# A change to a kernel

A Trainium2 kernel in Tile. Each change is traced through the code before it is run; then its result is given, and at the end why.

## The inputs

From the reference program:

~~~python
D_MODEL = 1024
BATCH = 1
SEQ = 256
DEPTH = 2
CHUNK = 64
Q_BLOCK = 128
NORM_EPS = 1e-6
NEG_INF = -1e30
N_EVEN = (DEPTH + 1) // 2
N_ODD = DEPTH // 2
RWKV_HEAD_DIM = 64
RWKV_WIDTH = D_MODEL // 2
RWKV_HEADS = RWKV_WIDTH // RWKV_HEAD_DIM
DECAY_LORA = 64
ICLR_LORA = 64
GATE_LORA = 160
RWKV_GN_EPS = 1e-5 * RWKV_HEAD_DIM
RWKV_SPLITS = (RWKV_WIDTH, 2 * RWKV_WIDTH, 3 * RWKV_WIDTH,
               3 * RWKV_WIDTH + DECAY_LORA, 3 * RWKV_WIDTH + DECAY_LORA + ICLR_LORA)
RWKV_COLS = 3 * RWKV_WIDTH + DECAY_LORA + ICLR_LORA + GATE_LORA
S5_WIDTH = D_MODEL - RWKV_WIDTH
S5_GROUP = 16
S5_GROUPS = S5_WIDTH // S5_GROUP
S5_STATE = 64
S5_DT_MIN = 1e-3
S5_DT_MAX = 1e-1
IN_COLS = RWKV_COLS + S5_WIDTH
MIX_WIDTH = RWKV_WIDTH + S5_WIDTH
DIFF_HEAD_DIM = 64
DIFF_V_DIM = 2 * DIFF_HEAD_DIM
DIFF_HEADS = D_MODEL // DIFF_V_DIM
DIFF_WIDTH = DIFF_HEADS * DIFF_V_DIM
MEM_LEN = 256
MEM_HEADS = 4
MEM_HEAD_DIM = D_MODEL // MEM_HEADS
D_FF = 2816
N_EXPERTS = 8
TOP_K = 2
~~~

## The kernel

This version passes the check below. Parts that the changes do not touch are left out, as marked.

~~~python
import math
from contextlib import ExitStack
import concourse.bass as bass
import concourse.tile as tile
from concourse import mybir
from concourse._compat import with_exitstack
F32 = mybir.dt.float32
F32R = mybir.dt.float32r
I32 = mybir.dt.int32
AF = mybir.ActivationFunctionType
ALU = mybir.AluOpType
AX = mybir.AxisListType
PSUM = bass.MemoryType.PSUM
D = 1024
T = 256
# ... lines 16 to 21 left out
MAGIC = 1.5 * 2 ** 23
GELU_C = math.sqrt(2.0 / math.pi)
# ... lines 24 to 36 left out
NCOLS = _at
def _layout(spec):
    d, at = {}, 0
    for name, n in spec:
        d[name] = (at, at + n)
        at += n
# ... lines 43 to 49 stand in the diff
    dbg = dbg or {}
    def pool(name, bufs, **kw):
        return ctx.enter_context(tc.tile_pool(name=name, bufs=bufs, **kw))
    const = pool("const", 1)
    sm = pool("sm", 3)
    W = {}
    def scoped(cx, name, bufs, **kw):
        return cx.enter_context(tc.tile_pool(name=name, bufs=bufs, reuse_waits="tile", **kw))
    def weight_pools(cx, raw, split, per=4):
        W["per"] = per
        W["raw"] = scoped(cx, "rawp", raw)
        W["spl"] = scoped(cx, "wp", split)
    ps_fl = pool("ps_fl", 2, space=PSUM)
    cst = const.tile([128, NCONST], F32, name="cst")
    cols = const.tile([128, NCOLS], F32, name="cols")
    def C(name):
        lo, hi = CONST[name]
        return cst[:, lo:hi]
    def col(name, i=0):
        lo, hi = COLS[name]
        return cols[:, lo + i:lo + i + 1]
    ident = C("ident")
    mhalf = const.tile([128, 32], F32, name="mhalf")
    nc.gpsimd.memset(mhalf, -0.5)
    def bcast_row(ap_row, n):
        return bass.AP(tensor=ap_row.tensor, offset=ap_row.offset, ap=[[0, 128], [1, n]])
    def chunks(src, nk=8, cw=512):
        per = W["per"]
        for r in range(0, nk, per):
            raw = W["raw"].tile([128, per * cw], F32, name="raw", tag="raw")
# ... lines 80 to 91 left out
        nc.tensor.matmul(out, lhsT=lt[1], rhs=r[0], start=False, stop=stop, **kw)
    def mm(out, lt, r, start=True, stop=True, **kw):
        nc.tensor.matmul(out, lhsT=lt, rhs=r, start=start, stop=stop, **kw)
    def rsqrt_small(dst, src, n, scale, eps, sm=sm):
# ... lines 96 to 105 stand in the diff
        return hn
    def transpose_split(src, dh, dl, c0, b, psp, tag, n=8):
        for g in range(0, n, 4):
            pt = psp.tile([128, 4, 128], F32, name="pt", tag=tag)
            for c in range(4):
                nc.tensor.transpose(pt[:, c], src[:, (g + c) * 128:(g + c + 1) * 128], ident)
            s = slice(c0 + g, c0 + g + 4)
            t = slice(b * 128, (b + 1) * 128)
            nc.scalar.activation(dh[:, s, t], pt, AF.Copy)
            nc.vector.tensor_tensor(dl[:, s, t], pt, dh[:, s, t], op=ALU.subtract)
# ... lines 116 to 127 stand in the diff
            p = [psp.tile([128, 512], F32, name="pm", tag=tag) for b in range(2)]
            for k, wh, wl in chunks(wsrc[n]):
                for b in range(2):
                    t = slice(b * 128, (b + 1) * 128)
                    mm3(p[b], (xt[0][:, k, t], xt[1][:, k, t]), (wh, wl), k == 0, k == 7)
            for b in range(2):
                evac(n, b, p[b])
    f2 = "p a b -> p (a b)"
    def bc(x, n):
        return x[:, None, :].to_broadcast([128, n, x.shape[1]])
    cright = ExitStack()
# ... lines 139 to 145 stand in the diff
    hk = scoped(cx, "hk", 1)
# ... lines 147 to 166 stand in the diff
    def feat_linear(src, groups, cw=512):
        for k, wh, wl in chunks(src, 8, cw):
            for p, m0, width, first in groups:
                mm3(p, (wh[:, m0:m0 + width], wl[:, m0:m0 + width]), (xt[0][:, k], xt[1][:, k]),
                    k == 0 and first, k == 7, skip_group_check=True)
    n16 = [0]
    def p16():
        n16[0] += 1
        return s5.tile([128, 16], F32, name=f"s5c{n16[0]}")
    def c16(name):
        lo, hi = COLS[name]
        return cols[:, lo:hi]
    gts, gstt, gtt = nc.gpsimd.tensor_scalar, nc.vector.scalar_tensor_tensor, nc.gpsimd.tensor_tensor
    rho, fr, fh, fl = [p16() for _ in range(4)]
# ... lines 181 to 187 stand in the diff
            n[0] += 1
            return sp.tile([128, 16], F32, name=f"s5t{n[0]}")
        dt, lr, th, tnh, nr, rr, sn_, cs_, cq, ra = [p16() for _ in range(10)]
        nc.gpsimd.memset(halfpi, math.pi / 2)
        nc.scalar.activation(dt, c16("log_dt"), AF.Exp)
        gtt(lr, c16("lam_re"), dt, op=ALU.mult)
        gtt(th, c16("lam_im"), dt, op=ALU.mult)
        nc.scalar.activation(rho, lr, AF.Exp)
        nc.scalar.activation(tnh, lr, AF.Tanh, scale=0.5)
        gts(nr, th, 1.0 / TWO_PI, MAGIC, op0=ALU.mult, op1=ALU.add)
        gts(nr, nr, MAGIC, None, op0=ALU.subtract)
# ... lines 199 to 202 left out
        gts(fh, fr, 1536.0, 1536.0, op0=ALU.add, op1=ALU.subtract)
# ... lines 204 to 208 left out
        nc.scalar.activation(cs_, rr, AF.Sin, scale=0.5)
        gtt(cq, cs_, cs_, op=ALU.mult)
# ... lines 211 to 214 left out
        gstt(e1, tnh, 2.0, den, op0=ALU.mult, op1=ALU.mult)
        gstt(mr, cq, 1.0, e1, op0=ALU.add, op1=ALU.mult)
        gtt(mr, mr, cq, op=ALU.add)
        gtt(mi, rho, sn_, op=ALU.mult)
        d2, cr, ci, tq = [p16() for _ in range(4)]
        lre, lim = c16("lam_re"), c16("lam_im")
        gtt(den, lre, lre, op=ALU.mult)
        gtt(d2, lim, lim, op=ALU.mult)
        gtt(den, den, d2, op=ALU.add)
        nc.vector.reciprocal(den, den)
        for dst, x, y_, op in ((cr, mr, mi, ALU.add), (ci, mi, mr, ALU.subtract)):
            gtt(dst, x, lre, op=ALU.mult)
            gtt(tq, y_, lim, op=ALU.mult)
# ... lines 228 to 234 stand in the diff
        b16 = lambda v: v[:, :, None].to_broadcast([128, 16, 16])
        gtt(x1, scw[:, 0], b16(cr), op=ALU.mult)
        gtt(x2, scw[:, 1], b16(ci), op=ALU.mult)
        for o in (0, 1):
            s = slice(o * 64, o * 64 + 64)
            gtt(cpad[s, 0, :, o * 16:o * 16 + 16], x1[s], x2[s], op=ALU.subtract)
        gtt(x1, scw[:, 0], b16(ci), op=ALU.mult)
        gtt(x2, scw[:, 1], b16(cr), op=ALU.mult)
        for o in (0, 1):
            s = slice(o * 64, o * 64 + 64)
# ... lines 245 to 253 stand in the diff
            nc.sync.dma_start(raw, src[:, r * 512:(r + 2) * 512])
            for j in range(2):
                wh = fwp.tile([128, 512], F32R, name="fwh", tag="fwh")
                wl = fwp.tile([128, 512], F32R, name="fwl", tag="fwl")
                rv = raw[:, j * 512:(j + 1) * 512]
                if gain is None:
                    nc.scalar.activation(wh, rv, AF.Copy)
                    nc.vector.tensor_tensor(wl, rv, wh, op=ALU.subtract)
                else:
                    g = col(gain, r + j)
                    nc.scalar.activation(wh, rv, AF.Copy, scale=g)
                    nc.vector.scalar_tensor_tensor(wl, rv, g, wh, op0=ALU.mult, op1=ALU.subtract)
                yield r + j, wh, wl
    kdr = [tc.dram_tile([4, 128, 512], F32, name=f"kdr{l}") for l in range(2)]
    vdr = [tc.dram_tile([4, 128, 512], F32, name=f"vdr{l}") for l in range(2)]
    mth = fkp.tile([128, 8, T], F32R, name="mth")
# ... lines 270 to 277 stand in the diff
                s1 = ss if i == 0 else smf.tile([128, 1], F32, name="ssb", tag="ssb")
                nc.scalar.activation(kx, mem[:, i * 512:(i + 1) * 512], AF.Square, accum_out=s1)
            nc.gpsimd.tensor_tensor(ss, ss, s1, op=ALU.add)
            rs = smf.tile([128, 1], F32, name="rs", tag="rs")
            rsqrt_small(rs, ss, 1, 1.0 / D, EPS, smf)
            nc.vector.tensor_scalar(mem, mem, rs, None, op0=ALU.mult)
            transpose_split(mem, mth, mtl, 0, b, ps_fl, "fl")
    def memory_kv(l):
# ... lines 286 to 289 left out
        for n in range(4):
# ... lines 291 to 295 left out
            for b in range(2):
# ... lines 297 to 305 left out
                rs = smf.tile([128, 2], F32, name="rsk", tag="ss2")
                rsqrt_small(rs, ss, 2, 1.0 / 256, EPS, smf)
                for j in range(2):
                    js = slice(j * 256, j * 256 + 256)
                    nc.scalar.activation(kx[:, js], p[b][:, js], AF.Copy, scale=rs[:, j:j + 1])
                pt = ps_fl.tile([128, 2, 2, 128], F32, name="ptf", tag="fl")
                for c in range(4):
                    nc.tensor.transpose(pt[:, c // 2, c % 2], kx[:, c * 128:(c + 1) * 128], ident)
                kx2 = fs2.tile([128, 2, 2, 128], F32, name="kx2", tag="kx")
# ... lines 315 to 336 stand in the diff
    bgc = COLS["b_glu"][0]
    nc.vector.tensor_scalar(hcol[:, 8:12], cols[:, bgc:bgc + 4], 0.5, None, op0=ALU.mult)
    rksel = rk.tile([128, 4, 2], F32, name="rksel")
    nc.gpsimd.memset(rksel, 0.0)
    rkc = COLS["r_k"][0]
# ... lines 342 to 347 stand in the diff
    feat_linear(a["hy_m"], ((p[0][:, 0:T], 0, 128, True), (p[0][:, T:], 128, 128, False),
                            (p[1][:32, 0:T], 256, 32, True)), 288)
    nc.scalar.activation(zm[:, 0:2, 1:], p[0].rearrange("p (a b) -> p a b", a=2), AF.Copy)
    nc.scalar.activation(zm[:32, 2, 1:], p[1][:32, 0:T], AF.Copy)
    def project(n):
        z = zp.tile([128, 4, T + 1], F32, name="z", tag="z")
        nc.gpsimd.memset(z[:, :, 0:1], 0.0)
        p = [ps_mm.tile([128, 2, T], F32, name="pm", tag="mm") for _ in range(2)]
        feat_linear(a["hy"][n], [(p[m // 2][:, m % 2], m * 128, 128, m % 2 == 0) for m in range(4)])
        for m2 in range(2):
            nc.scalar.activation(z[:, 2 * m2:2 * m2 + 2, 1:], p[m2], AF.Copy)
        return z
    def w4(name, tag="w4"):
        return wk.tile([128, 4, T], F32, name=name, tag=tag)
    def shift(z, mu, name):
        r = w4(name)
        nc.gpsimd.tensor_tensor(r, z[:, :, 0:T], z[:, :, 1:], op=ALU.subtract)
# ... lines 365 to 372 stand in the diff
        nc.vector.scalar_tensor_tensor(zr[:width, i], zr[:width, i], col(mu)[:width], zm[:width, i, 1:],
                                       op0=ALU.mult, op1=ALU.add)
    nc.scalar.activation(zr[0:64, 0], zr[0:64, 0], AF.Tanh)
    sg = rp.tile([128, 2, T], F32, name="sg")
    for i, width in ((1, 128), (2, 32)):
        nc.scalar.activation(sg[:width, i - 1], zr[:width, i], AF.Tanh, scale=0.5)
        nc.vector.tensor_scalar(sg[:width, i - 1], sg[:width, i - 1], 0.5, 0.5, op0=ALU.mult, op1=ALU.add)
    gt = rk.tile([128, 2, 512], F32, name="gt")
    for b in range(2):
        tb = slice(b * 128, (b + 1) * 128)
        pg = ps_mm.tile([128, 512], F32, name="pm", tag="mm")
# ... lines 384 to 388 left out
    for br, dst in ((0, lw), (1, av)):
        s = slice(br * 64, br * 64 + 64)
        for m2 in range(2):
            p = ps_mm.tile([128, 2, T], F32, name="pm", tag="mm")
# ... lines 393 to 395 left out
            for j in range(2):
                m = 2 * m2 + j
                nc.scalar.activation(dst[:, m], p[:, j], AF.Tanh, scale=0.5,
                                     bias=hcol[:, br * 4 + m:br * 4 + m + 1])
# ... lines 400 to 405 left out
    nc.vector.tensor_tensor_scan(cs.rearrange(f2), rst.rearrange(f2), lw.rearrange(f2), 0.0, op0=ALU.mult, op1=ALU.add)
# ... lines 407 to 412 left out
    nc.scalar.activation(en, cs, AF.Exp, scale=-1.0)
    k = shift(project(0), "mu_k", "k")
    kk = w4("kk")
    for m in range(4):
# ... lines 417 to 435 stand in the diff
        for j in range(2):
            mm(p[:, j], sel8[0:8, 2 * m2 + j], rst_)
        s = slice(2 * m2, 2 * m2 + 2)
        nc.vector.tensor_tensor(kk[:, s], kk[:, s], p, op=ALU.mult)
    bt = rk.tile([128, 4, T], F32, name="bt")
# ... lines 441 to 457 left out
        for p_ in range(4):
# ... lines 459 to 462 left out
    def tokmajor(src, name):
        d = rk.tile([128, 2, 512], F32, name=name)
        for b in range(2):
            p = ps_tr.tile([128, 4, 128], F32, name="pt", tag="tr")
            for m in range(4):
                nc.tensor.transpose(p[:, m], src[:, m, b * 128:(b + 1) * 128], ident)
            nc.scalar.activation(d[:, b], p.rearrange(f2), AF.Copy)
        return d
# ... lines 471 to 496 stand in the diff
    bd32 = H("bd32").rearrange("p (a c) -> p a c", a=4)
    bd64 = H("bd64").rearrange("p (a c) -> p a c", a=2)
    hs = lambda hd: slice(hd * 64, hd * 64 + 64)
    def head_matrices(b, q, xs0, os0):
# ... lines 501 to 507 stand in the diff
            hd = 4 * q + j
            p_, o = hd // 2, (hd % 2) * 64
            s = slice(o, o + 64)
            p = ps(4, 128)
            mm(p[:, 0], ar[s, p_, 0, tb], bt[s, p_, tb])
            mm(p[:, 1], bt[s, p_, tb], ar[s, p_, 1, tb])
            mm(p[:, 2:4], kt[s, p_, tb], ar[s, p_, :, tb])
# ... lines 515 to 517 left out
        for i, dst in ((0, xs0), (1, os0)):
# ... lines 519 to 521 left out
            nc.scalar.activation(dst[:, q * 256:(q + 1) * 256], p, AF.Copy)
        yield
        w, yd = H("eye32")[:, None, :].to_broadcast([128, 4, 32]), None
        for l in range(5):
            p = ps(4, 32)
            for j in range(4):
                mm(p[:, j], n2[:, j, 0], w[:, j])
# ... lines 529 to 543 stand in the diff
            yield
            p = ps(4, 128)
            for j in range(4):
                nc.tensor.transpose(p[:, j], wd[:, j].rearrange(f2), ident)
            yd = un.tile([128, 4, 128], F32, name="yd", tag="yd")
            nc.scalar.activation(yd, p, AF.Copy)
            yield
        w64 = un.tile([128, 4, 2, 32], F32, name="w64", tag="w64")
        nc.vector.tensor_tensor(w64, w[:, :, None, :].to_broadcast([128, 4, 2, 32]),
                                bd64[:, None].to_broadcast([128, 4, 2, 32]), op=ALU.mult)
# ... lines 554 to 560 stand in the diff
        for j in range(4):
            mm(p[:, j], yd[:, j], q64[:, j])
# ... lines 563 to 582 stand in the diff
        for c in range(2):
            step = 2 * b + c
# ... lines 585 to 611 stand in the diff
            step = 2 * b + c
            rows = slice(c * 64, c * 64 + 64)
            if step:
                for p_ in range(4):
                    mm(po[rows, p_ * 128:p_ * 128 + 128], ar[:, p_, 1, step * 64:step * 64 + 64], states[step][:, p_],
# ... lines 617 to 619 left out
        oc = os0
        nc.vector.tensor_tensor(oc, oc, po, op=ALU.add)
        st = sm.tile([128, 8], F32, name="st", tag="st8")
        nc.vector.tensor_reduce(st, g8(oc), axis=AX.X, op=ALU.add)
        nc.vector.tensor_scalar(st, st, 1.0 / 64, None, op0=ALU.mult)
        nc.vector.tensor_tensor(g8(oc), g8(oc), b8(st), op=ALU.subtract)
# ... lines 626 to 631 left out
        bv = u1.tile([128, 512], F32, name="bv", tag="bv")
        nc.gpsimd.tensor_tensor(g8(bv), g8(vtk[:, b]), b8(bon[:, b]), op=ALU.mult)
        nc.gpsimd.tensor_tensor(bv, bv, lnb, op=ALU.add)
        nc.vector.tensor_tensor(g8(oc), g8(oc), b8(rso), op=ALU.mult)
        nc.vector.tensor_tensor(oc, oc, lnw, op=ALU.mult)
        nc.vector.tensor_tensor(oc, oc, bv, op=ALU.add)
# ... lines 638 to 698 stand in the diff
                ms = slice(m * 128, m * 128 + 128)
                mm3(p[m // 2][:, m % 2], (wh[:, ms], wl[:, ms]), (gh[:, k], gl[:, k]),
                    k == 0 and m % 2 == 0, k == 3, skip_group_check=True)
        for m in range(4):
            t1 = s5w.tile([128, T], F32, name="t1", tag="ta")
            nc.scalar.activation(t1, p[m // 2][:, m % 2], AF.Tanh, scale=0.5, bias=hcol[:, 8 + m:9 + m])
            nc.vector.scalar_tensor_tensor(yb[:, m], t1, 1.0, yb[:, m], op0=ALU.add, op1=ALU.mult)
        nc.vector.tensor_scalar(yb, yb, 0.25, None, op0=ALU.mult)
        if "yb" in dbg:
            for m in range(4):
# ... lines 709 to 722 stand in the diff
        nc.vector.tensor_tensor(h[:, b, s], h[:, b, s], p, op=ALU.add)
    ep = lambda name, bufs: scoped(ce, name, bufs)
    ps_mm = pool("ps_mm2", 4, space=PSUM)
    ps_tr = pool("ps_tr2", 2, space=PSUM)
    weight_pools(ce, 3, 3)
    tok_linear((ymix_h, ymix_l), a["hy_out"], add_h, 2, ps_mm, "mm")
    cym.close()
    xtp = ep("xtp", 2)
    kvp = ep("kvp", 1)
    jp = ep("jp", 1)
# ... lines 733 to 735 left out
            for b in range(2):
                nc.sync.dma_start(dbg[name][b * 128:(b + 1) * 128, :], h[:, b])
    def cross_attention(l):
# ... lines 739 to 746 stand in the diff
            qx = aw.tile([128, 512], F32, name="qx", tag="kx")
            ss = sm.tile([128, 2], F32, name="ssq", tag="ss2")
            for j in range(2):
                js = slice(j * 256, j * 256 + 256)
                nc.scalar.activation(qx[:, js], p[:, js], AF.Square, accum_out=ss[:, j:j + 1])
            rs = sm.tile([128, 2], F32, name="rsq2", tag="rs2")
            rsqrt_small(rs, ss, 2, 1.0 / 256, EPS)
# ... lines 754 to 760 left out
            sc = ps_tr.tile([128, 2, T], F32, name="sc", tag="tr")
# ... lines 762 to 768 left out
            pr = aw.tile([128, 2, T], F32, name="pr", tag="pr0")
# ... lines 770 to 781 left out
            po = ps_tr.tile([128, 4, 128], F32, name="pt", tag="tr")
# ... lines 783 to 792 left out
    def dense_ffn():
        xt = norm_T(6, hb, xtp, jp, ps_tr)
        pd = [[ps_mm.tile([128, 512], F32, name="pm", tag="mm") for _ in range(2)] for _ in range(2)]
# ... lines 796 to 802 left out
        for i in range(11):
# ... lines 804 to 812 left out
            for m in range(2):
# ... lines 814 to 817 left out
                nc.vector.tensor_tensor(hl[:, m], sg, hh[:, m], op=ALU.subtract)
# ... lines 819 to 821 left out
        down(*prev)
        for b in range(2):
            for n in range(2):
# ... lines 825 to 831 stand in the diff
            nc.vector.tensor_tensor(lam[:, 2 * i], lam[:, 2 * i], lam[:, 2 * i + 1], op=ALU.mult)
            nc.vector.tensor_reduce(e2[:, i:i + 1], lam[:, 2 * i], axis=AX.X, op=ALU.add)
        nc.scalar.activation(e2, e2, AF.Exp)
        nlam = sm.tile([128, 1], F32, name="nlam", tag="nlam")
        nc.vector.tensor_tensor(nlam, e2[:, 1:2], e2[:, 0:1], op=ALU.subtract)
        nc.vector.tensor_scalar(nlam, nlam, -LAMBDA_INIT, None, op0=ALU.add)
        gg = sm.tile([128, 1], F32, name="ggd", tag="ggd")
        nc.vector.tensor_tensor(gg, col("dgq"), col("dgk"), op=ALU.mult)
# ... lines 840 to 846 stand in the diff
        vd = kvp.tile([128, 2, D], F32, name="vd", tag="vm")
        g8 = lambda x: x.rearrange("p (h v) -> p h v", h=8)
        def stats(p):
            sq = aw.tile([128, 512], F32, name="sqd", tag="kx")
            nc.scalar.activation(sq, p, AF.Square)
            ss = sm.tile([128, 8], F32, name="ss8", tag="ss8")
            nc.vector.tensor_reduce(ss, g8(sq), axis=AX.X, op=ALU.add)
            rs = sm.tile([128, 8], F32, name="rs8", tag="rs8")
            rsqrt_small(rs, ss, 8, 1.0 / 64, EPS)
            return rs
        def heads(n, b, p):
            rs = stats(p)
# ... lines 859 to 867 left out
            po = ps_mm.tile([128, 4, 128], F32, name="pod", tag="mm")
            hg = 512 // nk
            for j0 in range(0, 4, hg):
                lgs, sus = [], []
                for c in range(2):
                    rows = slice(c * 64, c * 64 + 64)
                    sc = ps_tr.tile([128, hg, nk], F32, name="scd", tag="tr")
# ... lines 875 to 907 left out
            on = aw.tile([128, 4, 128], F32, name="on", tag="kx")
# ... lines 909 to 920 left out
        def evac(n, b, p):
# ... lines 922 to 926 left out
            else:
                rs = stats(p)
# ... lines 929 to 947 left out
    raw_moe = ck.enter_context(tc.tile_pool(name="rawm", bufs=5, reuse_waits="tile", side="right"))
    cross_attention(1)
    dump("h1b")
    ce.close()
    cm = ExitStack()
    mp = lambda name, bufs: scoped(cm, name, bufs)
# ... lines 954 to 964 stand in the diff
    hnl = m1.tile([128, 2, D], F32R, name="hnl")
    sel = m1.tile([128, 2, 8], F32, name="sel")
    gate = m1.tile([128, 2, 8, 2], F32R, name="gate")
# ... lines 968 to 972 left out
    def route(b):
        hn = norm(hb[b], g, mx2)
# ... lines 975 to 988 left out
        t1, t2, dd, w12 = st("rm1", 1), st("rm2", 1), st("rdd", 1), st("rw", 2)
        v = nc.vector
        v.tensor_tensor(lg, lp_, br, op=ALU.add)
# ... lines 992 to 1001 left out
        v.tensor_tensor(t1, t1, t2, op=ALU.subtract)
        nc.scalar.activation(t1, t1, AF.Tanh, scale=0.5)
# ... lines 1004 to 1034 left out
    def gather(pr):
        gh = xg.tile([128, 8, 256], F32R, name="gh", tag="gh")
        gl = xg.tile([128, 8, 256], F32R, name="gl", tag="gl")
# ... lines 1038 to 1114 left out
    with tc.If(flag > 0):
        with ExitStack() as co:
            wo_ = co.enter_context(tc.tile_pool(name="ovw", bufs=3))
            o1p = co.enter_context(tc.tile_pool(name="ov1", bufs=1))
            for e in range(N_EXP):
# ... lines 1120 to 1125 left out
                xo = o1p.tile([128, 8, 128], F32, name="xo", tag="xo")
# ... lines 1127 to 1144 left out
                for s in range(7):
# ... lines 1146 to 1157 left out
                    ta = o1p.tile([128, 4, 128], F32, name="ta2", tag="ta2")
# ... lines 1159 to 1178 left out
def _constants():
# ... lines 1180 to 1189 left out
    c = fill(CONST, NCONST, {"ident": np.eye(128, dtype=f), "iota": np.tile(np.arange(T, dtype=f), (128, 1)),
                             "tri": (r < q).astype(f)})
# ... lines 1192 to 1197 left out
    for b in (1, 2, 4, 8, 16):
        lev.append(-((t // (2 * b) == r // (2 * b)) & (t // b % 2 == 1) & (r // b % 2 == 0)).astype(f))
    s8 = np.zeros((8, 4, 128), f)
    for p in range(4):
        s8[2 * p, p, :64] = 1
        s8[2 * p + 1, p, 64:] = 1
    hc = fill(HCONST, NHCONST, {
        "mask_n": np.concatenate([n32, off], 1), "mask_a": np.concatenate([incl, strict, incl], 1),
# ... lines 1206 to 1212 stand in the diff
    q, k = np.arange(T)[:, None], np.arange(T)[None, :]
    dist = np.abs(q - k).astype(np.float32)
    slopes = (2.0 ** (-8.0 * np.arange(1, 9) / 8)).astype(np.float32)
    bias = -slopes[:, None, None] * dist
    bias = np.where((k // 64) <= (q // 64), bias, np.float32(-1e30)).astype(np.float32)
    b0 = bias[:, 0:128, 0:128].transpose(1, 0, 2)
    b1 = bias[:, 128:256, :].transpose(1, 0, 2)
    return np.concatenate([b0, b1], 2).reshape(128, 8 * 384)
def _pack(inputs):
    import numpy as np
    I = {k: np.asarray(v) for k, v in inputs.items()}
# ... lines 1224 to 1233 left out
    hy = I["hy_w_in"][0]
# ... lines 1235 to 1238 left out
    cols = np.zeros((128, NCOLS), f)
# ... lines 1240 to 1270 left out
    for ri, n in enumerate(("s5_b_re", "s5_b_im")):
        bm = I[n][0].reshape(4, 4, 2, 64, 16)
# ... lines 1273 to 1307 left out
~~~

## The check

Each version is built for the chip and then run in the instruction-level simulator with its race detector on. The run must end, and the outputs must be finite and agree with the reference within bounds. A version can fail by a data race, a semaphore race, a deadlock, NaN or inf, wrong values, a read of memory that it has not written, or a refusal by the build. The simulator fills memory that was never written with NaN and refuses most reads of bytes that still belong to an earlier tile. Tile gives a tile its slot at its first write; tiles of one tag take their slots in the order in which the code first writes them, while other ready work may be reordered; a deadlock over slots is found when the kernel is built.

## Change 1, to the kernel above

~~~diff
--- before.py
+++ after.py
@@ -43,7 +43,7 @@
     return d, at
 CONST, NCONST = _layout((("ident", 128), ("iota", 256), ("tri", 128)))
 HCONST, NHCONST = _layout((("mask_n", 256), ("mask_a", 384), ("lev", 160), ("bd32", 128), ("bd64", 64),
-                           ("eye32", 32), ("bd", 128), ("sel2", 2), ("sel8", 512)))
+                           ("eye32", 32), ("bd", 128), ("sel48", 32), ("sel8", 512)))
 @with_exitstack
 def kernel_body(ctx: ExitStack, tc: tile.TileContext, a: dict, out: bass.AP, dbg=None):
     nc = tc.nc
@@ -96,10 +96,12 @@
         t = sm.tile([128, n], F32, name="rsq", tag="rsq")
         nc.gpsimd.tensor_scalar(t, src, scale, eps, op0=ALU.mult, op1=ALU.add)
         nc.gpsimd.tensor_tensor(dst, t, mhalf[:, :n], op=ALU.pow)
-    def norm(src, gain, jp):
+    def norm(src, gain, jp, inplace=False):
         hn = jp.tile([128, D], F32, name="hn", tag="hn")
         ss = sm.tile([128, 1], F32, name="ss", tag="ss")
         nc.scalar.activation(hn, src, AF.Square, accum_out=ss)
+        if inplace:
+            hn = src
         rs = sm.tile([128, 1], F32, name="rs", tag="rs")
         rsqrt_small(rs, ss, 1, 1.0 / D, EPS)
         nc.vector.scalar_tensor_tensor(hn, src, rs, gain, op0=ALU.mult, op1=ALU.mult)
@@ -116,12 +118,12 @@
     def new_xt(xtp):
         return (xtp.tile([128, 8, T], F32R, name="xh", tag="xh"),
                 xtp.tile([128, 8, T], F32R, name="xl", tag="xl"))
-    def norm_T(i, srcs, xtp, jp, psp):
+    def norm_T(i, srcs, xtp, jp, psp, inplace=False):
         g = jp.tile([128, D], F32, name="gain", tag="gain")
-        nc.scalar.dma_start(g, bcast_row(a["gains"][i:i + 1, :], D))
+        nc.sync.dma_start(g, bcast_row(a["gains"][i:i + 1, :], D))
         xh, xl = new_xt(xtp)
         for b in range(2):
-            transpose_split(norm(srcs[b], g, jp), xh, xl, 0, b, psp, "tr")
+            transpose_split(norm(srcs[b], g, jp, inplace), xh, xl, 0, b, psp, "tr")
         return xh, xl
     def tok_linear(xt, wsrc, evac, ntiles, psp, tag):
         for n in range(ntiles):
@@ -139,7 +141,6 @@
     fkp = scoped(cright, "fkp", 1, side="right")
     frw = scoped(cright, "frw", 2, side="right")
     fwp = scoped(cright, "fwp", 3, side="right")
-    fst = scoped(cright, "fst", 1, side="right")
     fs2 = scoped(cright, "fs2", 2, side="right")
     smf = scoped(cright, "smf", 2, side="right")
     cx = ExitStack()
@@ -147,20 +148,22 @@
     rk = scoped(cx, "rk", 1)
     s5 = scoped(cx, "s5", 1)
     ca = ExitStack()
-    ps_mm = scoped(ca, "ps_mm", 4, space=PSUM)
+    ps_s5 = scoped(cx, "ps_s5", 2, space=PSUM)
+    s5w = scoped(cx, "s5w", 2)
+    ps_mm = scoped(ca, "ps_mm", 2, space=PSUM)
     ps_tr = scoped(ca, "ps_tr", 2, space=PSUM)
-    weight_pools(ca, 4, 3, 2)
+    weight_pools(ca, 4, 2, 2)
     rp = scoped(ca, "rp", 1)
     cs_ = ExitStack()
     sp = scoped(cs_, "sp", 1)
     x0 = sp.tile([128, 2, D], F32, name="x0")
     for b in range(2):
         nc.sync.dma_start(x0[:, b], a["x"][b * 128:(b + 1) * 128, :])
-    nc.scalar.dma_start(cst, a["consts"])
-    xt = norm_T(0, [x0[:, b] for b in range(2)], rp, sp, ps_tr)
-    nc.scalar.dma_start(cols, a["cols"])
+    nc.sync.dma_start(cst, a["consts"])
+    xt = norm_T(0, [x0[:, b] for b in range(2)], rp, sp, ps_tr, True)
+    nc.sync.dma_start(cols, a["cols"])
     hcst = hk.tile([128, NHCONST], F32, name="hcst")
-    nc.scalar.dma_start(hcst, a["hconsts"])
+    nc.sync.dma_start(hcst, a["hconsts"])
     def H(name):
         lo, hi = HCONST[name]
         return hcst[:, lo:hi]
@@ -181,7 +184,7 @@
     halfpi = s5.tile([128, 1], F32, name="halfpi")
     cpad = s5.tile([128, 2, 16, 32], F32, name="cpad")
     sbw = s5.tile([128, 2, 4, 128], F32, name="sbw")
-    nc.scalar.dma_start(sbw, a["s5_b"])
+    nc.sync.dma_start(sbw, a["s5_b"])
     def s5_constants():
         n = [0]
         def p16():
@@ -228,7 +231,7 @@
             gtt(dst, dst, tq, op=op)
             gtt(dst, dst, den, op=ALU.mult)
         scw = sp.tile([128, 2, 16, 16], F32, name="scw")
-        nc.scalar.dma_start(scw, a["s5_c"])
+        nc.sync.dma_start(scw, a["s5_c"])
         nc.gpsimd.memset(cpad, 0.0)
         x1 = sp.tile([128, 16, 16], F32, name="s5x1")
         x2 = sp.tile([128, 16, 16], F32, name="s5x2")
@@ -245,9 +248,6 @@
             nc.vector.scalar_tensor_tensor(cpad[s, 1, :, o * 16:o * 16 + 16], x1[s], -1.0, x2[s],
                                            op0=ALU.mult, op1=ALU.subtract)
     s5_constants()
-    cs_.close()
-    zp = scoped(ca, "zp", 2)
-    wk = scoped(ca, "wk", 5)
     def fchunks(src, nk=8, gain=None):
         for r in range(0, nk, 2):
             raw = frw.tile([128, 1024], F32, name="fraw", tag="fraw")
@@ -270,8 +270,8 @@
     mtl = fkp.tile([128, 8, T], F32R, name="mtl")
     def memory_norm():
         for b in range(2):
-            mem = fst.tile([128, D], F32, name="mem", tag="mem")
-            nc.scalar.dma_start(mem, a["mem"][b * 128:(b + 1) * 128, :])
+            mem = sp.tile([128, D], F32, name="mem", tag="mem")
+            nc.sync.dma_start(mem, a["mem"][b * 128:(b + 1) * 128, :])
             ss = smf.tile([128, 1], F32, name="ss", tag="ss")
             for i in range(2):
                 kx = fs2.tile([128, 512], F32, name="kx", tag="kx")
@@ -315,22 +315,25 @@
                 for e in range(2):
                     nc.vector.tensor_scalar(kx2[:, :, e], pt[:, :, e], gg[:, e:e + 1], None, op0=ALU.mult)
                 nc.gpsimd.dma_start(kdr[l][2 * n + b], kx2.rearrange("p a b c -> p (a b c)"))
-    def low_priority(fn):
+    def low_priority(fn, by=100000):
         at = tc.cur_priority
-        tc.cur_priority = at + 100000
+        tc.cur_priority = at + by
         fn()
         tc.cur_priority = at
     def memory_work():
-        memory_norm()
         for l in range(2):
             memory_kv(l)
+    low_priority(memory_norm, 1000)
+    cs_.close()
+    zp = scoped(ca, "zp", 2)
+    wk = scoped(ca, "wk", 5)
     low_priority(memory_work)
     wlr = rp.tile([128, 512], F32, name="wlr")
-    nc.scalar.dma_start(wlr[0:64], a["w_up"])
-    nc.scalar.dma_start(wlr[64:128], a["a_up"])
+    nc.sync.dma_start(wlr[0:64], a["w_up"])
+    nc.sync.dma_start(wlr[64:128], a["a_up"])
     gup = rp.tile([128, 2, 512], F32, name="gup")
-    nc.scalar.dma_start(gup[:, 0], a["g_up"][0:128, :])
-    nc.scalar.dma_start(gup[0:32, 1], a["g_up"][128:160, :])
+    nc.sync.dma_start(gup[:, 0], a["g_up"][0:128, :])
+    nc.sync.dma_start(gup[0:32, 1], a["g_up"][128:160, :])
     hcol = rk.tile([128, 12], F32, name="hcol")
     w0c = COLS["w0"][0]
     nc.vector.tensor_scalar(hcol[:, 0:8], cols[:, w0c:w0c + 8], 0.5, None, op0=ALU.mult)
@@ -342,6 +345,58 @@
     for o in (0, 1):
         s = slice(o * 64, o * 64 + 64)
         nc.gpsimd.tensor_copy(rksel[s, :, o:o + 1], cols[s, rkc:rkc + 4, None])
+    uT = s5.tile([128, 4, T], F32, name="uT")
+    yb = uT
+    def s5_scan():
+        iota = C("iota")
+        for m in range(4):
+            py = ps_s5.tile([128, T], F32, name="py", tag="s5")
+            for q in range(4):
+                j = 4 * m + q
+                rows = slice(32 * q, 32 * q + 32)
+                ta = s5w.tile([128, T], F32, name="ta", tag="ta")
+                tb_ = s5w.tile([128, T], F32, name="tb", tag="tb")
+                sc = s5w.tile([128, 2, T], F32, name="scs", tag="scs")
+                jc = lambda v: v[:, j:j + 1]
+                nc.vector.tensor_scalar(ta, iota, jc(fr), MAGIC, op0=ALU.mult, op1=ALU.add)
+                nc.scalar.activation(tb_, iota, AF.Copy, scale=jc(fh))
+                gstt(tb_, ta, MAGIC, tb_, op0=ALU.subtract, op1=ALU.subtract)
+                gstt(ta, iota, jc(fl), tb_, op0=ALU.mult, op1=ALU.subtract)
+                nc.vector.tensor_scalar(ta, ta, 0.5, -0.5, op0=ALU.min, op1=ALU.max)
+                nc.scalar.activation(sc[:, 1], ta, AF.Sin, scale=6.283185)
+                nc.scalar.activation(tb_, ta, AF.Abs)
+                nc.scalar.activation(sc[:, 0], tb_, AF.Sin, scale=-6.283185, bias=halfpi)
+                pbu = ps_s5.tile([128, 2, T], F32, name="pbu", tag="s5")
+                for ri in range(2):
+                    mm(pbu[:, ri], sbw[rows, ri, m], uT[rows, m])
+                xc = s5w.tile([128, 2, T], F32, name="xc", tag="xc")
+                z = s5w.tile([128, 2, T], F32, name="zz", tag="zz")
+                bc2 = lambda v: v[:, None, :].to_broadcast([128, 2, T])
+                nc.vector.tensor_tensor(xc, pbu, bc2(sc[:, 0]), op=ALU.mult)
+                nc.vector.tensor_tensor(z, pbu, bc2(sc[:, 1]), op=ALU.mult)
+                gtt(xc[:, 0], xc[:, 0], z[:, 1], op=ALU.add)
+                gtt(xc[:, 1], xc[:, 1], z[:, 0], op=ALU.subtract)
+                for ri in range(2):
+                    nc.vector.tensor_tensor_scan(z[:, ri], jc(rho).to_broadcast([128, T]), xc[:, ri], 0.0,
+                                                 op0=ALU.mult, op1=ALU.add)
+                nc.vector.tensor_tensor(xc, z, bc2(sc[:, 0]), op=ALU.mult)
+                nc.vector.tensor_tensor(z, z, bc2(sc[:, 1]), op=ALU.mult)
+                gtt(xc[:, 0], xc[:, 0], z[:, 1], op=ALU.subtract)
+                gtt(xc[:, 1], xc[:, 1], z[:, 0], op=ALU.add)
+                for ri in range(2):
+                    mm(py[rows], cpad[:, ri, j], xc[:, ri], ri == 0, ri == 1)
+            nc.vector.scalar_tensor_tensor(yb[:, m], uT[:, m], col("s5_d", m), py, op0=ALU.mult, op1=ALU.add)
+            t1 = s5w.tile([128, T], F32, name="t1", tag="ta")
+            nc.scalar.activation(t1, yb[:, m], AF.Square)
+            nc.vector.tensor_scalar(t1, t1, 0.044715, 1.0, op0=ALU.mult, op1=ALU.add)
+            nc.vector.tensor_tensor(t1, t1, yb[:, m], op=ALU.mult)
+            nc.scalar.activation(t1, t1, AF.Tanh, scale=GELU_C)
+            nc.vector.scalar_tensor_tensor(yb[:, m], t1, 1.0, yb[:, m], op0=ALU.add, op1=ALU.mult)
+    p = [ps_mm.tile([128, 2, T], F32, name="pm", tag="mm") for _ in range(2)]
+    feat_linear(a["hy"][3], [(p[m // 2][:, m % 2], m * 128, 128, m % 2 == 0) for m in range(4)])
+    for m2 in range(2):
+        nc.scalar.activation(uT[:, 2 * m2:2 * m2 + 2], p[m2], AF.Copy)
+    low_priority(s5_scan, 50000)
     zm = rp.tile([128, 3, T + 1], F32, name="zm")
     nc.gpsimd.memset(zm[:, :, 0:1], 0.0)
     p = [ps_mm.tile([128, 512], F32, name="pm", tag="mm") for _ in range(2)]
@@ -365,8 +420,6 @@
         for m in range(4):
             nc.vector.scalar_tensor_tensor(r[:, m], r[:, m], col(mu, m), z[:, m, 1:], op0=ALU.mult, op1=ALU.add)
         return r
-    uT = s5.tile([128, 4, T], F32, name="uT")
-    yb = s5.tile([128, 4, T], F32, name="yb")
     zr = rp.tile([128, 3, T], F32, name="zr")
     for i, (mu, width) in enumerate((("mu_wa", 128), ("mu_g0", 128), ("mu_g1", 32))):
         nc.vector.tensor_tensor(zr[:width, i], zm[:width, i, 0:T], zm[:width, i, 1:], op=ALU.subtract)
@@ -417,19 +470,12 @@
         nc.vector.tensor_scalar(kk[:, m], k[:, m], col("k_k", m), None, op0=ALU.mult)
     sq = w4("sq")
     nc.scalar.activation(sq, kk, AF.Square)
-    pk = ps_tr.tile([128, 2, 8], F32, name="pk", tag="tr")
-    for b in range(2):
-        for p_ in range(4):
-            mm(pk[:, b, 2 * p_:2 * p_ + 2], sq[:, p_, b * 128:(b + 1) * 128], H("sel2"))
-    rs = rk.tile([128, 2, 8], F32, name="rs_kk")
-    t = sm.tile([128, 2, 8], F32, name="t_kk", tag="t_kk")
-    nc.vector.tensor_scalar(t, pk, 1e-24, None, op0=ALU.max)
-    nc.gpsimd.tensor_tensor(rs, t, mhalf[:, 0:16].rearrange("p (a b) -> p a b", a=2), op=ALU.pow)
-    pr = ps_tr.tile([128, 2, 128], F32, name="pr", tag="tr")
-    for b in range(2):
-        nc.tensor.transpose(pr[:8, b], rs[:, b], ident)
-    rst_ = rk.tile([8, T], F32, name="rst_")
-    nc.scalar.activation(rst_, pr[:8].rearrange(f2), AF.Copy)
+    pk = ps_tr.tile([8, T], F32, name="pk", tag="tr")
+    for p_ in range(4):
+        mm(pk, H("sel48")[:, p_ * 8:p_ * 8 + 8], sq[:, p_], p_ == 0, p_ == 3)
+    rst_ = rp.tile([8, T], F32, name="rst_")
+    nc.vector.tensor_scalar(rst_, pk, 1e-24, None, op0=ALU.max)
+    nc.gpsimd.tensor_tensor(rst_, rst_, mhalf[:8, 0:1].to_broadcast([8, T]), op=ALU.pow)
     sel8 = H("sel8").rearrange("p (a b) -> p a b", a=4)
     for m2 in range(2):
         p = ps_mm.tile([128, 2, T], F32, name="pm", tag="mm")
@@ -471,26 +517,21 @@
     vtk = tokmajor(v, "vtk")
     ktk = tokmajor(kt, "ktk")
     btk = tokmajor(bt, "btk")
-    p = [ps_mm.tile([128, 2, T], F32, name="pm", tag="mm") for _ in range(2)]
-    feat_linear(a["hy"][3], [(p[m // 2][:, m % 2], m * 128, 128, m % 2 == 0) for m in range(4)])
-    for m2 in range(2):
-        nc.scalar.activation(uT[:, 2 * m2:2 * m2 + 2], p[m2], AF.Copy)
     ca.close()
     cym = ExitStack()
     ymp = scoped(cym, "ymp", 1, side="right")
     ymix_h, ymix_l = new_xt(ymp)
-    ps_bm = scoped(cx, "ps_bm", 2, space=PSUM)
-    ps_rc = scoped(cx, "ps_rc", 2, space=PSUM)
-    ps_s5 = scoped(cx, "ps_s5", 2, space=PSUM)
-    un = scoped(cx, "un", 2)
+    ps_bm = scoped(cx, "ps_bm", 4, space=PSUM)
+    un = scoped(cx, "un", 3)
+    u2 = scoped(cx, "u2", 2)
+    rs2 = scoped(cx, "rs2", 2)
     rb = scoped(cx, "rb", 1)
     u4 = scoped(cx, "u4", 4)
     u1 = scoped(cx, "u1", 1)
-    s5w = scoped(cx, "s5w", 2)
     lnw = rb.tile([128, 512], F32, name="lnw")
-    nc.scalar.dma_start(lnw, bcast_row(a["ln"][0:1, :], 512))
+    nc.sync.dma_start(lnw, bcast_row(a["ln"][0:1, :], 512))
     lnb = rb.tile([128, 512], F32, name="lnb")
-    nc.scalar.dma_start(lnb, bcast_row(a["ln"][1:2, :], 512))
+    nc.sync.dma_start(lnb, bcast_row(a["ln"][1:2, :], 512))
     lev = H("lev").rearrange("p (l c) -> p l c", l=5)
     mask_n = H("mask_n").rearrange("p (a c) -> p a c", a=2)
     mask_a = H("mask_a").rearrange("p (a c) -> p a c", a=3)
@@ -501,7 +542,7 @@
         tb = slice(b * 128, (b + 1) * 128)
         def ps(*shape):
             return ps_bm.tile([128, *shape], F32, name="pm", tag="bm")
-        n2 = un.tile([128, 4, 2, 128], F32, name="n2", tag="n2")
+        n2 = u4.tile([128, 4, 2, 128], F32, name="n2", tag="n2")
         arb = u4.tile([128, 4, 128], F32, name="arb", tag="arb")
         a2 = u1.tile([128, 4, 2, 128], F32, name="a2", tag="a2")
         for j in range(4):
@@ -529,15 +570,14 @@
             qq = un.tile([128, 4, 32], F32, name="qq", tag="qq")
             nc.vector.tensor_tensor(qq, p, bc(lev[:, l], 4), op=ALU.mult)
             yield
-            w2 = u4.tile([128, 4, 32], F32, name="w2", tag="w2")
             if l:
                 p = ps(4, 32)
                 for j in range(4):
                     mm(p[:, j], yd[:, j], qq[:, j])
-                nc.vector.tensor_tensor(w2, w, p, op=ALU.add)
+                nc.vector.tensor_tensor(w, w, p, op=ALU.add)
             else:
-                nc.vector.tensor_tensor(w2, w, qq, op=ALU.add)
-            w = w2
+                w0_, w = w, u4.tile([128, 4, 32], F32, name="w2", tag="w2")
+                nc.vector.tensor_tensor(w, w0_, qq, op=ALU.add)
             wd = un.tile([128, 4, 4, 32], F32, name="wd", tag="wd")
             nc.vector.tensor_tensor(wd, w[:, :, None, :].to_broadcast([128, 4, 4, 32]),
                                     bd32[:, None].to_broadcast([128, 4, 4, 32]), op=ALU.mult)
@@ -554,7 +594,7 @@
         p = ps(4, 64)
         for j in range(4):
             mm(p[:, j], n2[:, j, 1], w64[:, j].rearrange(f2))
-        q64 = u1.tile([128, 4, 64], F32, name="q64", tag="q64")
+        q64 = u2.tile([128, 4, 64], F32, name="q64", tag="q64")
         nc.scalar.activation(q64, p, AF.Copy, scale=-1.0)
         yield
         p = ps(4, 64)
@@ -563,20 +603,19 @@
         yt = u4.tile([128, 4, 64], F32, name="yt", tag="yt")
         nc.vector.tensor_tensor(yt, w64.rearrange("p a b c -> p a (b c)"), p, op=ALU.add)
         return arb, yt
-    def block_matrices(b):
-        xs0 = un.tile([128, 512], F32, name="xs0", tag="xs0")
-        os0 = un.tile([128, 512], F32, name="os0", tag="os0")
-        gens = [head_matrices(b, q, xs0, os0) for q in range(2)]
+    def all_matrices():
+        xo = [[u2.tile([128, 512], F32, name=n, tag=n) for n in ("xs0", "os0")] for _ in range(2)]
+        gens = {(b, q): head_matrices(b, q, *xo[b]) for b in range(2) for q in range(2)}
         res = {}
-        while len(res) < 2:
-            for q, g in enumerate(gens):
-                if q not in res:
+        while len(res) < 4:
+            for k, g in gens.items():
+                if k not in res:
                     try:
                         next(g)
                     except StopIteration as e:
-                        res[q] = e.value
-        return [res[q][0] for q in range(2)], [res[q][1] for q in range(2)], xs0, os0
-    states = [None] + [rb.tile([128, 4, 128], F32, name=f"S{i}") for i in range(1, 4)]
+                        res[k] = e.value
+        return [([res[b, q][0] for q in range(2)], [res[b, q][1] for q in range(2)], *xo[b]) for b in range(2)]
+    states = [None] * 4
     def block_recurrence(b, arbs, yts, xs0, os0):
         tb = slice(b * 128, (b + 1) * 128)
         us = u1.tile([128, 512], F32, name="us", tag="us")
@@ -585,27 +624,28 @@
             rows = slice(c * 64, c * 64 + 64)
             tcs = slice(step * 64, step * 64 + 64)
             if step:
-                px = ps_rc.tile([128, 512], F32, name="pm", tag="rc")
+                px = ps_bm.tile([128, 512], F32, name="pm", tag="bm")
                 for p_ in range(4):
                     mm(px[rows, p_ * 128:p_ * 128 + 128], ar[:, p_, 0, tcs], states[step][:, p_])
                 nc.vector.tensor_tensor(xs0[rows], xs0[rows], px[rows], op=ALU.add)
-            pu = ps_rc.tile([128, 512], F32, name="pm", tag="rc")
+            pu = ps_bm.tile([128, 512], F32, name="pm", tag="bm")
             for hd in range(8):
                 mm(pu[rows, hs(hd)], yts[hd // 4][rows, hd % 4], xs0[rows, hs(hd)])
             nc.scalar.activation(us[rows], pu[rows], AF.Copy, scale=-1.0)
             if step < 3:
-                pS = ps_rc.tile([128, 4, 128], F32, name="pm", tag="rc")
+                pS = ps_bm.tile([128, 4, 128], F32, name="pm", tag="bm")
                 for p_ in range(4):
                     ps_ = slice(p_ * 128, p_ * 128 + 128)
                     mm(pS[:, p_], ktk[rows, b, ps_], vtk[rows, b, ps_], start=True, stop=False)
                     mm(pS[:, p_], btk[rows, b, ps_], us[rows, ps_], start=False, stop=True)
-                sn, so = states[step + 1], states[step]
+                sn, so = rs2.tile([128, 4, 128], F32, name="S", tag="S"), states[step]
+                states[step + 1] = sn
                 for p_ in range(4):
                     dc = ec[:, p_, step, 64:65]
                     nc.vector.scalar_tensor_tensor(sn[:, p_], pS[:, p_], dc, H("bd"), op0=ALU.mult, op1=ALU.mult)
                     if step:
                         nc.vector.scalar_tensor_tensor(sn[:, p_], so[:, p_], dc, sn[:, p_], op0=ALU.mult, op1=ALU.add)
-        po = ps_rc.tile([128, 512], F32, name="pm", tag="rc")
+        po = ps_bm.tile([128, 512], F32, name="pm", tag="bm")
         for hd in range(8):
             mm(po[:, hs(hd)], arbs[hd // 4][:, hd % 4], us[:, hs(hd)], start=hd == 0, stop=False, skip_group_check=True)
         for c in range(2):
@@ -638,61 +678,13 @@
         nc.vector.tensor_tensor(oc, oc, gt[:, b], op=ALU.mult)
         if "ya" in dbg:
             nc.sync.dma_start(dbg["ya"][tb, :], oc)
-        transpose_split(oc, ymix_h, ymix_l, 0, b, ps_rc, "rc", n=4)
-    for b in range(2):
-        block_recurrence(b, *block_matrices(b))
-    def s5_scan():
-        iota = C("iota")
-        for m in range(4):
-            py = ps_s5.tile([128, T], F32, name="py", tag="s5")
-            for q in range(4):
-                j = 4 * m + q
-                rows = slice(32 * q, 32 * q + 32)
-                ta = s5w.tile([128, T], F32, name="ta", tag="ta")
-                tb_ = s5w.tile([128, T], F32, name="tb", tag="tb")
-                sc = s5w.tile([128, 2, T], F32, name="scs", tag="scs")
-                jc = lambda v: v[:, j:j + 1]
-                nc.vector.tensor_scalar(ta, iota, jc(fr), MAGIC, op0=ALU.mult, op1=ALU.add)
-                nc.scalar.activation(tb_, iota, AF.Copy, scale=jc(fh))
-                gstt(tb_, ta, MAGIC, tb_, op0=ALU.subtract, op1=ALU.subtract)
-                gstt(ta, iota, jc(fl), tb_, op0=ALU.mult, op1=ALU.subtract)
-                nc.vector.tensor_scalar(ta, ta, 0.5, -0.5, op0=ALU.min, op1=ALU.max)
-                nc.scalar.activation(sc[:, 1], ta, AF.Sin, scale=6.283185)
-                nc.scalar.activation(tb_, ta, AF.Abs)
-                nc.scalar.activation(sc[:, 0], tb_, AF.Sin, scale=-6.283185, bias=halfpi)
-                pbu = ps_s5.tile([128, 2, T], F32, name="pbu", tag="s5")
-                for ri in range(2):
-                    mm(pbu[:, ri], sbw[rows, ri, m], uT[rows, m])
-                xc = s5w.tile([128, 2, T], F32, name="xc", tag="xc")
-                xs_ = s5w.tile([128, 2, T], F32, name="xs_", tag="xs_")
-                bc2 = lambda v: v[:, None, :].to_broadcast([128, 2, T])
-                nc.vector.tensor_tensor(xc, pbu, bc2(sc[:, 0]), op=ALU.mult)
-                nc.vector.tensor_tensor(xs_, pbu, bc2(sc[:, 1]), op=ALU.mult)
-                zi = s5w.tile([128, 2, T], F32, name="zi", tag="zi")
-                gtt(zi[:, 0], xc[:, 0], xs_[:, 1], op=ALU.add)
-                gtt(zi[:, 1], xc[:, 1], xs_[:, 0], op=ALU.subtract)
-                z = s5w.tile([128, 2, T], F32, name="zz", tag="zi")
-                for ri in range(2):
-                    nc.vector.tensor_tensor_scan(z[:, ri], jc(rho).to_broadcast([128, T]), zi[:, ri], 0.0,
-                                                 op0=ALU.mult, op1=ALU.add)
-                nc.vector.tensor_tensor(xc, z, bc2(sc[:, 0]), op=ALU.mult)
-                nc.vector.tensor_tensor(xs_, z, bc2(sc[:, 1]), op=ALU.mult)
-                gtt(zi[:, 0], xc[:, 0], xs_[:, 1], op=ALU.subtract)
-                gtt(zi[:, 1], xs_[:, 0], xc[:, 1], op=ALU.add)
-                for ri in range(2):
-                    mm(py[rows], cpad[:, ri, j], zi[:, ri], ri == 0, ri == 1)
-            nc.vector.scalar_tensor_tensor(yb[:, m], uT[:, m], col("s5_d", m), py, op0=ALU.mult, op1=ALU.add)
-            t1 = s5w.tile([128, T], F32, name="t1", tag="ta")
-            nc.scalar.activation(t1, yb[:, m], AF.Square)
-            nc.vector.tensor_scalar(t1, t1, 0.044715, 1.0, op0=ALU.mult, op1=ALU.add)
-            nc.vector.tensor_tensor(t1, t1, yb[:, m], op=ALU.mult)
-            nc.scalar.activation(t1, t1, AF.Tanh, scale=GELU_C)
-            nc.vector.scalar_tensor_tensor(yb[:, m], t1, 1.0, yb[:, m], op0=ALU.add, op1=ALU.mult)
+        transpose_split(oc, ymix_h, ymix_l, 0, b, ps_bm, "bm", n=4)
+    for b, m in enumerate(all_matrices()):
+        block_recurrence(b, *m)
+    def s5_gate():
         gh, gl = ymix_h[:, 4:8], ymix_l[:, 4:8]
         nc.scalar.activation(gh, yb, AF.Copy, scale=0.5)
         nc.vector.scalar_tensor_tensor(gl, yb, 0.5, gh, op0=ALU.mult, op1=ALU.subtract)
-    def s5_gate():
-        gh, gl = ymix_h[:, 4:8], ymix_l[:, 4:8]
         p = [ps_s5.tile([128, 2, T], F32, name="pm", tag="s5") for _ in range(2)]
         for k, wh, wl in fchunks(a["w_glu"], 4):
             for m in range(4):
@@ -709,14 +701,13 @@
                 nc.sync.dma_start(dbg["yb"].rearrange("t (m c) -> m c t", c=128)[m], yb[:, m])
         nc.scalar.activation(ymix_h[:, 4:8], yb, AF.Copy)
         nc.vector.tensor_tensor(ymix_l[:, 4:8], yb, ymix_h[:, 4:8], op=ALU.subtract)
-    s5_scan()
     s5_gate()
     cx.close()
     ce = ExitStack()
     hp = ctx.enter_context(tc.tile_pool(name="hp", bufs=1, reuse_waits="tile"))
     h = hp.tile([128, 2, D], F32, name="h")
     for b in range(2):
-        nc.scalar.dma_start(h[:, b], a["x"][b * 128:(b + 1) * 128, :])
+        nc.sync.dma_start(h[:, b], a["x"][b * 128:(b + 1) * 128, :])
     hb = [h[:, b] for b in range(2)]
     def add_h(n, b, p):
         s = slice(n * 512, (n + 1) * 512)
@@ -739,8 +730,8 @@
         kT = kvp.tile([128, 2, 2, 4, 128], F32, name="kT", tag="kT")
         vm = kvp.tile([128, 2, D], F32, name="vm", tag="vm")
         for i in range(4):
-            nc.scalar.dma_start(kT[:, i // 2, i % 2].rearrange(f2), kdr[l][i])
-            nc.scalar.dma_start(vm[:, i // 2, (i % 2) * 512:(i % 2 + 1) * 512], vdr[l][i])
+            nc.sync.dma_start(kT[:, i // 2, i % 2].rearrange(f2), kdr[l][i])
+            nc.sync.dma_start(vm[:, i // 2, (i % 2) * 512:(i % 2 + 1) * 512], vdr[l][i])
         xt = norm_T(2 + l, hb, xtp, jp, ps_tr)
         ot = new_xt(xtp)
         def evac(n, b, p):
@@ -825,7 +816,7 @@
                 add_h(n, b, pd[b][n])
     def diff_attention():
         lam = memp.tile([128, 4, 64], F32, name="lam", tag="lam")
-        nc.scalar.dma_start(lam.rearrange("p a b -> p (a b)"),
+        nc.sync.dma_start(lam.rearrange("p a b -> p (a b)"),
                             bass.AP(tensor=a["lam"].tensor, offset=a["lam"].offset, ap=[[0, 128], [1, 256]]))
         e2 = sm.tile([128, 2], F32, name="e2", tag="e2")
         for i in range(2):
@@ -840,7 +831,7 @@
         gs = sm.tile([128, 1], F32, name="gsd", tag="gsd")
         nc.vector.tensor_scalar(gs, col("dsub"), 1.0 - LAMBDA_INIT, None, op0=ALU.mult)
         ali = memp.tile([128, 8, 384], F32, name="ali", tag="ali")
-        nc.scalar.dma_start(ali.rearrange("p a b -> p (a b)"), a["alibi"])
+        nc.sync.dma_start(ali.rearrange("p a b -> p (a b)"), a["alibi"])
         xt = norm_T(1, hb, xtp, jp, ps_tr)
         ot = new_xt(xtp)
         kT = kvp.tile([128, 8, T], F32, name="kTd", tag="kT")
@@ -954,11 +945,11 @@
     m1 = mp("m1", 1)
     mx2 = mp("mx2", 2)
     g = m1.tile([128, D], F32, name="gain7")
-    nc.scalar.dma_start(g, bcast_row(a["gains"][7:8, :], D))
+    nc.sync.dma_start(g, bcast_row(a["gains"][7:8, :], D))
     wr = m1.tile([128, 8, 8], F32, name="wr")
-    nc.scalar.dma_start(wr, a["w_router"])
+    nc.sync.dma_start(wr, a["w_router"])
     br = m1.tile([128, 8], F32, name="br")
-    nc.scalar.dma_start(br, bcast_row(a["b_router"][0:1, :], 8))
+    nc.sync.dma_start(br, bcast_row(a["b_router"][0:1, :], 8))
     iota8 = C("iota")[:, 0:8]
     iota128 = C("iota")[:, 0:128]
     hnh = m1.tile([128, 2, D], F32R, name="hnh")
@@ -1206,7 +1197,7 @@
         "lev": np.concatenate(lev, 1), "bd32": (r // 32 == q // 32).astype(f),
         "bd64": (r // 32 % 2 == np.arange(64)[None, :] // 32).astype(f),
         "eye32": (r % 32 == np.arange(32)[None, :]).astype(f), "bd": chunk.astype(f),
-        "sel2": np.stack([i < 64, i >= 64], 1).astype(f), "sel8": s8.reshape(8, 512)})
+        "sel48": np.stack([(i // 64 + 2 * p == e) for p in range(4) for e in range(8)], 1).astype(f), "sel8": s8.reshape(8, 512)})
     return c, hc
 def _alibi():
     import numpy as np
~~~

### Trace

1. Hunks in order.
 - `sel2` (2 columns) becomes `sel48` (32).
 - `norm` and `norm_T` gain `inplace`; many loads move from `nc.scalar` to `nc.sync`.
 - The `fst` pool is gone; `mem` goes to `sp`.
 - `ps_s5` (2) and `s5w` (2) open early in `cx`; `ps_mm` goes 4 to 2; the weight split pool goes 3 to 2.
 - `cs_.close()`, `zp` and `wk` come after `memory_norm`, which runs at +1000.
 - `uT` and `s5_scan` move early, with `yb = uT`, in-place `xc`/`z`, and +50000.
 - The `kk` norm uses `pk` [8, T] and `rst_` in `rp`.
 - `ps_bm` is 4 and `ps_rc` is gone; `un` is 3; `u2` and `rs2` are new with 2; `n2` is in `u4`.
 - `w` is updated in place; `q64` is in `u2`; `all_matrices` interleaves four generators.
 - The states rotate through `rs2`; `s5_gate` takes over the `gh`/`gl` writes.

2. `norm(..., inplace=True)`: the Square goes to the `hn` tile for `accum_out`. Then `hn = src`, and one Vector instruction writes `x0` from `x0` at the same addresses. Does anyone need the old `x0`? `h` is loaded from `a["x"]` again, so no. Closed.

3. PSUM banks. First phase: `ps_fl` 2 + `ps_s5` 2 + `ps_mm` 2 + `ps_tr` 2 = 8. After `ca.close()`: 2 + 2 + `ps_bm` 4 = 8. After `cx.close()`: 2 + 4 + 2 = 8. `[128, 2, T]` in fp32 is 2 KiB, one bank. The Trainium skill's PSUM page gives 8 banks of 2 KiB, so this fits exactly. `ps_s5` and `s5w` open before the `ca` pools and outlive them, so the nesting holds.

4. `ps_mm` with 2 slots: `project`, the `zm` block and the `uT` block each open two accumulators and evacuate both with Copy before the next pair is needed. No printed user holds three. Closed for the printed lines.

5. `mem` in `sp`: `memory_norm` is issued before `cs_.close()`, and `mem` is not read by `memory_kv` as printed. `zp`/`wk` tiles over those bytes wait through `reuse_waits="tile"`. The +1000 delays `memory_norm` but gives it no input from `wk`. No circle there.

6. S5 in place. `z` = pbu·sin and `xc` = pbu·cos. Then `xc[0] += z[1]` and `xc[1] -= z[0]`, the old `zi` pair. The scan reads `xc` and writes `z`. Next `xc = z*cos` is written before `z = z*sin`, which is the needed order. Finally xc0 − z1 and xc1 + z0 equal the old values. Closed.

7. `yb = uT`: for m = 0 all four q matmuls read `uT[rows, 0]` before `yb[:, 0]` is written; m = 1 reads `uT[rows, 1]`, untouched; m = 3 is the same. The last read of `uT[:, m]` is the instruction that overwrites it. `ps_s5`: pbu(q=0) takes one slot, `py` the other at its first write, and pbu(q=1) reuses the first after `xc`/`z` read it. No circle.

8. `sel48`: the column for (p, e) is p·8+e and holds 1 where i//64 + 2p = e. `pk` = Σ_p sel48_pᵀ·sq[:, p], an [8, 256] output with start at p=0 and stop at p=3. Row e is the sum over head e. `sel8` row 2p drives partitions 0–63 of block p and row 2p+1 the rest, so they match. GpSimd reads `rst_` and `mhalf`, both in SBUF; Vector alone reads PSUM. The old `sel2` stacked `i < 64` on axis 1, so `i` is a 128-vector and the new stack is [128, 32]. Closed.

9. Four generators. Every one has the same yields, and `all_matrices` advances each once per round, so they are in lockstep: g0=(0,0), g1=(0,1), g2=(1,0), g3=(1,1). The segments of a level are:
 - A: psum, mm with `w`, `qq`, yield.
 - B: (psum, mm `yd`,`qq` if l), `w`, `wd`, yield.
 - C: psum, transposes of `wd`, `yd`, yield.

 `n2`, `arb`, `w2`, `yt` have 4 slots, one per generator.

10. `qq` has 3 slots in `un`. qq3 waits for qq0, read by B0's matmul at l=1. B0's `bm` tile comes after A3's, and A3's matmul needs `n2` and `w` only. A3 holds one bank, three remain, B0 writes and qq0 is freed. It resolves.

11. `wd`, 3 slots: wd3 waits for C0's transposes. C0's psum follows B3's psum, which does not need wd3. It resolves. `yd`, 3 slots: yd3(l) waits for B0(l+1). C3 and A3 hold two banks, A0 to A2 are freed by `qq` 0 to 2, and B0 finds a bank. It resolves, at l=0, 2 and 3 alike.

12. The tail after l=4. Segment D: `w64 = un.tile(... tag="w64")`, `p = ps(4, 64)`, `mm(p[:, j], n2[:, j, 1], w64[:, j].rearrange(f2))`, `q64`, `yield`. Segment E: `p = ps(4, 64)`, `mm(p[:, j], yd[:, j], q64[:, j])`, `yt = w64 + p`. Code order of the `bm` tiles: D0, D1, D2, D3, E0, E1, E2, E3.

13. `w64` slots: `un` has 3.
 - w64_0, w64_1, w64_2 fill them.
 - w64_3 waits for w64_0 to be released. Its last reader is E0's `nc.vector.tensor_tensor(yt, w64.rearrange(...), p, op=ALU.add)`, which reads E0's psum.
 - E0's psum is in tag `bm` and is first written after D3's psum.
 - D3's first write is the matmul that reads w64_3.

 So w64_3 → E0 add → E0 psum → D3 psum → w64_3, a circle.

14. Can a free bank break it? D0's and D1's banks are freed by `q64` 0 and 1. `q64` (2 slots) holds q64_2 until E0's matmul, so D2 keeps its bank. Banks remain free, yet the order of first writes in tag `bm` still puts D3 ahead of E0. The earlier version had two generators and `un` of 2, so w64_1 always had a slot. Its `q64` with one slot resolved because D1's matmul did not read `q64`. In the new tail, `w64` is upstream of D3's psum write, unlike `qq` and `yd`.

15. Is the lockstep broken anywhere? Every `yield` is unconditional on q and b in the printed lines; the lines left out (515 to 517, 519 to 521) come before the first printed `yield`, and an extra yield there would be common to all four. From `w64` to `return` all lines are printed. The circle stands.

16. Remaining places. The `rs2` states: S1, S2 in two slots; S3 takes S1's slot. S1's last readers are step 1's `po` matmul and S2's update, both in or before block 0; S3 is written in step 2, in block 1. In block 1, `po` reads states 2 and 3, both live. `gh`/`gl` are now written in `s5_gate` before the GLU matmuls. These close. The left-out lines and the SBUF total cannot be formed from the print.

17. Ranking: the only fault found is the slot circle over `w64` and `bm`. It follows from the code order on every schedule and would be found when the kernel is built. The forecast is a deadlock; its weak point is how strictly a first write in `bm` is kept behind an earlier tile that is not ready.

Verdict before the run: it deadlocks (chance of passing: 15 in 100).

### Result

The version deadlocked.

~~~text
DeadlockException: Deadlock detected!
Tile bv_3365 (needed by I-3366, InstTensorTensor from kernel.py::673) is waiting for a slot of tag 'bv' (without tag= or offset=, a tile's tag is its name) of pool 'u1' (bufs=1); all of that tag's slots are held by bv_3270.
Tile w64_3148 (needed by I-3149, InstTensorTensor from kernel.py::592) is waiting for a slot of tag 'w64' (without tag= or offset=, a tile's tag is its name) of pool 'un' (bufs=3); all of that tag's slots are held by w64_3121, w64_3130, w64_3139.
Tile yd_3119 (needed by I-3120, InstActivation from kernel.py::589) is waiting for a slot of tag 'yd' (without tag= or offset=, a tile's tag is its name) of pool 'un' (bufs=3); all of that tag's slots are held by yd_3098, yd_3105, yd_3112.
Tile q64_3146 (needed by I-3147, InstActivation from kernel.py::598) is waiting for a slot of tag 'q64' (without tag= or offset=, a tile's tag is its name) of pool 'u2' (bufs=2); all of that tag's slots are held by q64_3128, q64_3137.
Tile raw_8113 (needed by I-8114, InstDMACopy from kernel.py::80) is waiting for a slot of tag 'raw' (without tag= or offset=, a tile's tag is its name) of pool 'rawm' (bufs=5); all of that tag's slots are held by raw_7989, raw_8011, raw_8033, raw_8055, raw_8091.
If the tiles on a line above must be live at the same time, raise bufs= for their tag or give some of them another tag.
  line 1295, in kernel: with tile.TileContext(nc, schedule_with_timeline_sim=True) as tc:
~~~

## Trying a fix

Step 13 found this circle: w64_3148 is the fourth generator's tile, while w64_3121, w64_3130 and w64_3139 hold `un` (bufs=3). A repair needs four live `w64` slots. Writing `yt` in place over `w64` in `u4` gives them and saves SBUF.

~~~diff
--- before.py
+++ after.py
@@ -589,5 +589,5 @@
             nc.scalar.activation(yd, p, AF.Copy)
             yield
-        w64 = un.tile([128, 4, 2, 32], F32, name="w64", tag="w64")
+        w64 = u4.tile([128, 4, 2, 32], F32, name="w64", tag="w64")
         nc.vector.tensor_tensor(w64, w[:, :, None, :].to_broadcast([128, 4, 2, 32]),
                                 bd64[:, None].to_broadcast([128, 4, 2, 32]), op=ALU.mult)
@@ -601,6 +601,6 @@
         for j in range(4):
             mm(p[:, j], yd[:, j], q64[:, j])
-        yt = u4.tile([128, 4, 64], F32, name="yt", tag="yt")
-        nc.vector.tensor_tensor(yt, w64.rearrange("p a b c -> p a (b c)"), p, op=ALU.add)
+        yt = w64.rearrange("p a b c -> p a (b c)")
+        nc.vector.tensor_tensor(yt, yt, p, op=ALU.add)
         return arb, yt
     def all_matrices():
~~~

With four slots, D3's matmul no longer waits for E0. At that point C3, D2, D3 and E0 need exactly four `bm` banks; E0's matmul then frees `yd` and `q64`, so both other waits clear. The in-place add keeps the same addresses, and D's matmuls have read `w64` before. SBUF use falls by 3 KiB per partition. A race or wrong value that the deadlock hid remains the risk, which is moderate. Chance of passing: 82 in 100.

The patched version passed the check.

The run confirms that the patched version builds and passes, though it was not run on a chip. It cures the circle and gives up neither lockstep nor any other part of the change. The in-place `yt` was not tested apart from the move to `u4`, so its need is not proven; four slots alone break the circle. "A repair needs four live `w64` slots" is too strict even in lockstep: a PSUM tag of their own for the tiles of segment E would also take the order of D3 before E0 out of the circle. That was not tried.

## Why change 1 failed

The deciding rule is the tag's first-write order, stated with the check: in `bm`, generator 0's last tile (E0) may not be written ahead of generator 3's tile of segment D (D3), so a free bank is no help. `yd` and `q64` keep three and two slots in the patched version, so `w64` was the root. Before the change, two generators shared two `un` slots, and each had its own `w64`.

On a chip. The build stops while the instructions are being ordered, so no program exists and nothing reaches a chip.

The trace in hindsight. Steps 12 and 13 decided it. Step 10 is false: "A3 holds one bank, three remain". At l=1 the transpose tile of generator 3 also holds a bank, since its `yd` waits for B0, so two remain; step 11 counts this correctly. Step 11 names only l=0, 2 and 3 for `yd`; its rule that yd3(l) waits for B0(l+1) does not hold at l=4, where there is no next level and `yd` of generator 3 waits for E0. Step 14 accordingly omits that bank: two are held and two are free, so its conclusion that banks remain stands. The first result settles the doubt of step 17: a free bank does not let E0 pass D3. Step 15 touched left-out lines before the first printed yield, but the circle did not rest on them.

To carry over. When more generators are interleaved in lockstep, count for each tag the tiles live across a yield, the last level and tail included. Ask whether the tile that lacks a slot feeds the first write of a tile, in PSUM or SBUF, that stands ahead, in the same tag, of the one whose consumer would free the slot.
